# A change to a kernel

A Trainium2 kernel in Tile for eight cores. Each change is traced through the code before it is run; then its result is given, and at the end why.

## The inputs

From the reference program:

~~~python
D_MODEL = 1024
BATCH = 1
SEQ = 256
DEPTH = 2
DEC_BATCH = 1
DEC_SEQ = 1024
PAST_LEN = 512
GRID_W = 64
D_MIX = 2 * D_MODEL
A_INNER = D_MIX // 2
A_HEAD_DIM = 64
A_HEADS = A_INNER // A_HEAD_DIM
A_GROUPS = 4
A_HPG = A_HEADS // A_GROUPS
A_D_STATE = 128
A_GN = A_GROUPS * A_D_STATE
A_CONV = 4
A_CONV_CH = A_INNER + 2 * A_GN
A_CHUNK = 128
A_IN = A_INNER + A_CONV_CH + 2 * A_HEADS
B_CH = D_MIX // 2
B_CONV = 31
B_IN = 3 * B_CH
L0_IN = A_IN + B_IN
L0_OUT = A_INNER + B_CH
C_WIDTH = D_MIX
C_GROUPS = 16
C_GROUP_DIM = C_WIDTH // C_GROUPS
C_CHUNK = 128
L1_IN = 3 * C_WIDTH
ALPHA = (2 * DEPTH) ** 0.25
BETA = (8 * DEPTH) ** -0.25
LN_EPS = 1e-5
RMS_EPS = 1e-5
POS_BASE = 10000.0
kernel_name = "hybrid_ssd_conformer_gmlp_diffusion_step"
_first_inputs = setup_float32
_narrow_inputs = setup_float32
~~~

The reference program's inputs, by name, type and shape, before any split over the cores:

~~~text
x_prompt: bfloat16 [1, 256, 1024]
x_sample: bfloat16 [1, 1024, 1024]
state_ssd_fwd_l0: bfloat16 [1, 16, 64, 128]
state_ssd_bwd_l0: bfloat16 [1, 16, 64, 128]
c: bfloat16 [1, 1024]
c_ctx: bfloat16 [1024]
ada_w_l0: bfloat16 [1024, 3072]
ada_b_l0: bfloat16 [3072]
w_in_l0: bfloat16 [1024, 6176]
a_conv_w_l0: bfloat16 [4, 2048]
a_conv_b_l0: bfloat16 [2048]
a_dt_bias_f_l0: bfloat16 [16]
a_dt_bias_b_l0: bfloat16 [16]
a_log_f_l0: bfloat16 [16]
a_log_b_l0: bfloat16 [16]
a_d_l0: bfloat16 [16]
a_norm_w_l0: bfloat16 [1024]
b_conv_w_l0: bfloat16 [31, 1024]
b_conv_b_l0: bfloat16 [1024]
b_ln_g_l0: bfloat16 [1024]
b_ln_b_l0: bfloat16 [1024]
w_out_l0: bfloat16 [2048, 1024]
ln_g_l0: bfloat16 [1024]
ln_b_l0: bfloat16 [1024]
ada_w_l1: bfloat16 [1024, 3072]
ada_b_l1: bfloat16 [3072]
w_in_l1: bfloat16 [1024, 6144]
c_ln_g_l1: bfloat16 [2048]
c_ln_b_l1: bfloat16 [2048]
c_ws_l1: bfloat16 [16, 128, 128]
c_bs_l1: bfloat16 [16, 128]
w_out_l1: bfloat16 [2048, 1024]
ln_g_l1: bfloat16 [1024]
ln_b_l1: bfloat16 [1024]
~~~

## The kernel

This version passes the check below. Parts that the changes do not touch are left out, as marked.

~~~python
import numpy as np
from concourse import mybir
import concourse.bass as bass
import concourse.tile as tile
from concourse.libnrt import PhysicalAddress, logical_to_physical_core_id
from concourse.replica_groups import get_dma_mask_from_physical
BF = mybir.dt.bfloat16
F32 = mybir.dt.float32
ACT = mybir.ActivationFunctionType
OP = mybir.AluOpType
RG = [list(range(8))]
ALPHA = 4.0 ** 0.25
EPS = 1e-5
CORES = ("core_a", "core_b", "hbm")
def input_shard_spec():
    return {
        "ada_w_l0": (None, CORES),
        "ada_w_l1": (None, CORES),
        "ada_b_l0": (CORES,),
        "ada_b_l1": (CORES,),
        "state_ssd_fwd_l0": (None, CORES, None, None),
        "state_ssd_bwd_l0": (None, CORES, None, None),
# ... lines 23 to 30 left out
def _bf(a):
    import jax.numpy as jnp
    return np.asarray(jnp.asarray(a, dtype=jnp.float32).astype(jnp.bfloat16))
# ... lines 34 to 37 left out
    le = (i[:, None] <= i[None, :])
# ... lines 39 to 54 left out
def kernel(tc, ins, outs):
# ... lines 56 to 63 left out
    def after(inst, *prev, sync=True):
        cls = mybir.DependencyClass.Sync if sync else mybir.DependencyClass.NoSync
        for p in prev:
            if p is not None:
                tc.add_manual_dep(inst.ins, p.ins.name, mybir.DependencyInfo(cls, mybir.DependencyReason.DATA), reason="order")
    def W(name, cols, w):
        return ins[name].rearrange("(k p) n -> p k n", p=128)[:, :, cols:cols + w]
    from contextlib import ExitStack
    es = ExitStack()
    with es:
# ... lines 74 to 77 left out
        def ps(tag="mm", shape=(128, 512), dt=F32, bufs=3):
            return pp.tile(list(shape), dt, name=tag, tag=tag, bufs=bufs)
# ... lines 80 to 82 left out
        S_ = esS.enter_context(tc.sbuf_pool(name="ssd", bufs=3, reuse_waits="tile"))
# ... lines 84 to 87 left out
        adaw = [ap.tile([128, 8, 384], BF, name="adaw", tag="adaw") for l in range(1)]
        adab = [cp.tile([1, 384], BF, name=f"adab{l}") for l in range(2)]
        crow = cp.tile([16, 128], BF, name="crow")
        masks = cp.tile([128, 5, 128], BF, name="masks")
        M_GT, M_LT, M_LE, M_GE, EYE = (masks[:, m, :] for m in range(5))
        pos = ap.tile([80, 1024], BF, name="pos")
        post = ap.tile([128, 320], BF, name="post")
        dgb = xp.tile([128, 8, 4, 32], BF, name="dgb")
        upad = xp.tile([128, 1332], BF, name="upad")
        U4 = xp.tile([128, 4, 1328], BF, name="U4")
        hT = xp.tile([128, 8, 1280], BF, name="hT")
        w0 = xp.tile([128, 8, 900], BF, name="w0")
        raw = [xp.tile([128, 1288], BF, name=f"raw{j}") for j in range(3)]
        xsT = xp.tile([128, 1280], BF, name="xsT")
        dga = xp.tile([128, 12, 128], BF, name="dga")
# ... lines 103 to 106 left out
        def load_w0(m, eng):
            eng.dma_start(out=w0[:, :, 128 * m:128 * m + 128], in_=wsrc[:, :, bass.ds(offs[m], 128)])
        xpr = ins["x_prompt"].rearrange("o (c p) n -> p (o c) n", p=128)
        xsa = ins["x_sample"].rearrange("o (c p) n -> p (o c) n", p=128)
        xtg = [ap.tile([128, n, 1024], BF, name=f"xtok{i}", tag=f"xtok{i}") for i, n in enumerate((2, 4, 4))]
# ... lines 112 to 120 left out
        ones = cp.tile([128, 128], BF, name="ones")
        nc.vector.memset(ones[:], 1.0)
        vr = cp.tile([128, 128], BF, name="vr")
        nc.vector.memset(vr[:], 0.0)
        wbr = cp.tile([32, 128], BF, name="wbr")
        nc.vector.memset(wbr[:], 0.0)
        hrow = cp.tile([1, 10], BF, name="hrow")
        st_in = l0.tile([128, 2, 128], BF, name="st_in")
# ... lines 129 to 146 left out
        def smalls(n):
            for o_, i_ in small[:n]:
                q_.dma_start(out=o_, in_=i_)
            del small[:n]
# ... lines 151 to 166 left out
        sel_o = ap.tile([80, 128], BF, name="sel_o")
        q_.dma_start(out=pos[:], in_=pos_d[0:80, 0:1024])
        q_.dma_start(out=sel_o[:], in_=pos_d[0:80, bass.ds(1024 + pid * 128, 128)])
        o1024 = cp.tile([128, 128], BF, name="o1024")
        nc.vector.memset(o1024[:], 1.0 / 1024)
        o256 = cp.tile([128, 128], BF, name="o256")
        nc.vector.memset(o256[:], 1.0 / 256)
        zrow = cp.tile([1, 512], BF, name="zrow")
        nc.vector.memset(zrow[:], 0.0)
        csil = cp.tile([16, 128], BF, name="csil")
# ... lines 177 to 179 left out
        cT = cp.tile([128, 2, 8], BF, name="cT")
        nc.vector.tensor_copy(cT[:], pct[:].rearrange("p (c k) -> p c k", c=2))
        def adaln(l):
# ... lines 183 to 187 left out
            mine = cp.tile([128, 6], F32, name=f"amine{l}")
            nc.vector.tensor_copy(mine[:], pa[:])
            al = cp.tile([128, 8, 6], F32, name=f"aall{l}")
# ... lines 191 to 194 left out
            sc1 = cp.tile([128, 8, 2], F32, name=f"sc1_{l}")
# ... lines 196 to 199 left out
        def evac(out, in_):
            nev[0] += 1
            if nev[0] % 2:
                return nc.vector.tensor_copy(out, in_)
            return nc.scalar.activation(out, in_, ACT.Copy)
        sh0, sc0, ga0 = ada0
        TB = ((0, 256), (256, 512), (768, 512))
        def xT(gi):
            t0, n = TB[gi]
            if t0 == 0:
                for k in range(0, 8, 2):
                    p = ps(shape=(128, 2, 256))
                    for k2 in range(2):
                        for q in range(2):
                            nc.tensor.matmul(p[:, k2, 128 * q:128 * q + 128], xtg[0][:, q, 128 * (k + k2):128 * (k + k2) + 128], EYE, start=True, stop=True)
                    evac(hT[:, k:k + 2, 0:256], p[:])
                for k in range(8):
                    nc.vector.tensor_scalar(hT[:, k, 0:256], hT[:, k, 0:256], sc0[:, k, 0:1], sh0[:, k, 0:1], OP.mult, OP.add)
                return
            for k in range(8):
                p = ps()
                for q in range(n // 128):
                    nc.tensor.matmul(p[:, 128 * q:128 * q + 128], xtg[gi][:, q, 128 * k:128 * k + 128], EYE, start=True, stop=True)
                if k < 4:
                    r0 = (t0 - 256) // 64
                    pe = pq[:, 16 * k + r0:16 * k + r0 + 8].unsqueeze(2).broadcast_to([128, 8, 64])
                else:
                    pe = pq[:, 64 * k - 192:64 * k - 128].unsqueeze(1).broadcast_to([128, 8, 64])
                nc.vector.scalar_tensor_tensor(hT[:, k, t0:t0 + n].rearrange("p (r c) -> p r c", c=64), p[:].rearrange("p (r c) -> p r c", c=64),
                                               sc0[:, k, 1:2], pe, OP.mult, OP.add)
        pq = ap.tile([128, 320], F32, name="pq")
        for k in range(8):
            cs = slice(16 * k, 16 * k + 16) if k < 4 else slice(64 * k - 192, 64 * k - 128)
            nc.vector.tensor_scalar(pq[:, cs], post[:, cs], sc0[:, k, 1:2], sh0[:, k, 1:2], OP.mult, OP.add)
        xT(0)
        pv = ps("pcs", (128, 160), BF, bufs=2)
        nc.tensor.transpose(pv[:, 0:128], vr[:], EYE)
        nc.tensor.transpose(pv[:, 128:160], wbr[:], EYE[0:32, 0:32])
        vc = cp.tile([128, 160], F32, name="vc")
        nc.vector.tensor_copy(vc[:], pv[:])
        ph = ps("pcs", (128, 10), bufs=2)
        nc.tensor.matmul(ph[:], ones[0:1, :], hrow[:], start=True, stop=True)
        hb = cp.tile([128, 10], F32, name="hb")
        nc.vector.tensor_copy(hb[:], ph[:])
        aneg = l0.tile([128, 4], F32, name="aneg")
        ae = nc.scalar.activation(aneg[:], hb[:, 4:8], ACT.Exp)
        for k in range(12):
            nc.gpsimd.tensor_scalar(dga[:, k, :], EYE, vc[:, 32 + k:33 + k], None, OP.mult)
        dI = l0.tile([128, 2, 128], BF, name="dI")
        for h in range(2):
            nc.gpsimd.tensor_scalar(dI[:, h, :], EYE, hb[:, 8 + h:9 + h], None, OP.mult)
        q32 = cp.tile([128, 32], BF, name="q32")
        with nc.allow_low_precision("0/1"):
            nc.vector.tensor_reduce(q32[:], EYE.rearrange("p (b t) -> p t b", b=4), mybir.AxisListType.X, OP.add)
        wbh = cp.tile([128, 32], BF, name="wbh")
        nc.vector.tensor_scalar(wbh[:], vc[:, 128:160], 0.5, None, OP.mult)
        nc.gpsimd.tensor_tensor(dgb[:].rearrange("p k q c -> p (k q) c"), wbh[:].unsqueeze(2).broadcast_to([128, 32, 32]),
                                q32[:].unsqueeze(1).broadcast_to([128, 32, 32]), OP.mult)
        x0a = t1.tile([128, 8, 160], BF, name="xa")
        def own_tokens():
            for k0 in (0, 4):
                p = ps(shape=(128, 4, 128))
                for k in range(4):
                    cs = slice(128 * (k0 + k), 128 * (k0 + k) + 128)
                    nc.tensor.matmul(p[:, k, :], xo_s[:, cs], EYE, start=True, stop=False)
                    nc.tensor.matmul(p[:, k, :], pos[:, cs], sel_o[:], start=False, stop=True)
                nc.scalar.activation(x0a[:, k0:k0 + 4, 32:160], p[:], ACT.Copy, scale=ALPHA)
            p = ps(shape=(128, 8, 32))
            for k in range(8):
                nc.tensor.matmul(p[:, k, :], xo_p[:, 128 * k:128 * k + 128], EYE[0:32, 0:32], start=True, stop=True)
            nc.scalar.activation(x0a[:, :, 0:32], p[:], ACT.Copy, scale=ALPHA)
        def proj(m, t0, n):
            p = ps()
            for k in range(8):
                nc.tensor.matmul(p[:, 0:n], w0[:, k, 128 * m:128 * m + 128], hT[:, k, t0:t0 + n], start=(k == 0), stop=(k == 7))
            return p
        def a2a_view(t, t0, n):
            if t0 < 256:
                return t[:, t0 // 32:(t0 + n) // 32, 0:32]
            s = (t0 - 256) // 128
            return t[:, s:s + n // 128, 32:160]
        def tokv(p, t0, n):
            w = 32 if t0 < 256 else 128
            return p.rearrange("p (s f) -> p s f", f=w)
        RO = lambda t0: 2 + t0 if t0 < 256 else 260 + t0 - 256
        pdt = ps("pcs", (128, 10, 4), bufs=2)
        for j in range(3):
            nc.gpsimd.memset(raw[j][:, 0:2], 0.0)
            nc.gpsimd.memset(raw[j][:, 258:260], 0.0)
            nc.gpsimd.memset(raw[j][:, 1284:1288], 0.0)
        last_silu = []
        bcT = [l0.tile([128, 1280], BF, name=f"bct{j}") for j in (1, 2)]
        BT, CT = bcT
        xsB = l0.tile([128, 10, 256], BF, name="xsB")
        def in_proj(t0, n):
            for j in range(3):
                p = proj(3 + j, t0, n)
                nc.scalar.activation(raw[j][:, RO(t0):RO(t0) + n], p[:, 0:n], ACT.Copy)
            for c in range(t0 // 128, (t0 + n) // 128):
                for k in range(8):
                    nc.tensor.matmul(pdt[:, c, :], hT[:, k, 128 * c:128 * c + 128], w0[:, k, 896:900], start=(k == 0), stop=False)
                nc.tensor.matmul(pdt[:, c, :], ones[0:1, :], hrow[:, 0:4], start=False, stop=True)
        def conv4(t0, n):
            for j in range(3):
                p = ps()
                for k in range(4):
                    o = RO(t0) + k - 2
                    nc.tensor.matmul(p[:, 0:n], dga[:, 4 * j + k, :], raw[j][:, o:o + n], start=(k == 0), stop=(k == 3))
                last_silu.append(nc.scalar.activation((xsT, BT, CT)[j][:, t0:t0 + n], p[:, 0:n], ACT.Silu, bias=vc[:, 44 + j:45 + j]))
                after(last_silu[-1], spl, sync=False)
            nch = n // 128
            p = ps(shape=(128, 4, 256), dt=BF)
            for q in range(nch):
                for j in range(2):
                    nc.tensor.transpose(p[:, q, 128 * j:128 * j + 128], (xsT, BT)[j][:, t0 + 128 * q:t0 + 128 * q + 128], EYE)
            nc.vector.tensor_copy(xsB[:, t0 // 128:t0 // 128 + nch, :], p[:, 0:nch, :])
        UO = lambda t0: 16 + t0 if t0 < 256 else 288 + t0 - 256
        nc.gpsimd.memset(upad[:, 0:16], 0.0)
        nc.gpsimd.memset(upad[:, 272:288], 0.0)
        nc.gpsimd.memset(upad[:, 1312:1332], 0.0)
        gsrc = l0.tile([128, 8, 160], BF, name="gsrc")
        usrc = l0.tile([128, 8, 160], BF, name="usrc")
        uall = l0.tile([128, 8, 160], BF, name="uall")
        gall = l0.tile([128, 8, 160], BF, name="gall")
        sz = l0.tile([128, 1280], BF, name="sz")
        glu_th = []
        def tanh_of(p, n, late=True):
            th = sp.tile([128, 512], BF, name="th")
            t = nc.scalar.activation(th[:, 0:n], p[:, 0:n], ACT.Tanh, scale=0.5)
            if late:
                after(t, *last_silu, sync=False)
            else:
                glu_th.append(t)
            return th
        def zp(i):
            t0, n = TB[i]
            p = proj(6, t0, n)
            th = tanh_of(p, n)
            nc.vector.scalar_tensor_tensor(sz[:, t0:t0 + n], th[:, 0:n], 1.0, p[:, 0:n], OP.add, OP.mult)
        def glu(i):
            t0, n = TB[i]
            th = tanh_of(proj(1, t0, n), n, False)
            p = proj(0, t0, n)
            nc.vector.scalar_tensor_tensor(upad[:, UO(t0):UO(t0) + n], th[:, 0:n], 1.0, p[:, 0:n], OP.add, OP.mult)
        def shifts():
            for j in range(4):
                for q in range(4):
                    nc.sync.dma_start(out=U4[32 * j:32 * j + 32, q, :], in_=upad[32 * q:32 * q + 32, j:j + 1328])
        def conv31(i):
            t0, n = TB[i]
            p = ps()
            for k in range(8):
                o = UO(t0) + 4 * k - 15
                for q in range(4):
                    nc.tensor.matmul(p[32 * q:32 * q + 32, 0:n], dgb[:, k, q, :], U4[:, q, o:o + n], start=(k == 0), stop=(k == 7), tile_position=(0, 32 * q))
            nc.scalar.activation(a2a_view(usrc, t0, n), tokv(p[:, 0:n], t0, n), ACT.Identity, bias=vc[:, 47:48])
        def gatep(i):
            t0, n = TB[i]
            p = proj(2, t0, n)
            th = tanh_of(p, n)
            nc.vector.scalar_tensor_tensor(a2a_view(gsrc, t0, n), tokv(th[:, 0:n], t0, n), 1.0, tokv(p[:, 0:n], t0, n), OP.add, OP.mult)
        def a2a(d, s, stream):
            with tc.collective(replica_groups=RG, stream=stream, shared_outs=[d[:]], sems=1) as cc:
                inc = cc.remote_dma_broadcast_einops(d[:], s[:], remote_sem=cc.sems[0], rearrange="R p S f -> S p R f")
                cc.wait_inc(cc.sems[0], inc, acquire=[d[:]])
        xo = ap.tile([128, 2, 1024], BF, name="xtok0", tag="xtok0")
# ... lines 366 to 374 left out
        dt = l0.tile([128, 10, 4], F32, name="dt")
        spl = nc.scalar.activation(dt[:], pdt[:], ACT.Softplus)
        after(spl, ae, *glu_th, sync=False)
        dta = l0.tile([128, 10, 4], F32, name="dta")
        nc.vector.scalar_tensor_tensor(dta[:], dt[:], -1.0, aneg[:].unsqueeze(1).broadcast_to([128, 10, 4]), OP.mult, OP.mult)
        own_tokens()
        adaw.append(ap.tile([128, 8, 384], BF, name="adaw1", tag="adaw"))
# ... lines 382 to 384 left out
        def expand(src, nm):
            e = t1.tile([128, 8, 160], BF, name=nm)
            nc.vector.tensor_copy(e[:, :, 0:32], src[:, :, 0:1].broadcast_to([128, 8, 32]))
            nc.vector.tensor_copy(e[:, :, 32:160], src[:, :, 1:2].broadcast_to([128, 8, 128]))
            return e
        sh1, sc1, ga1 = ada1
        mg = t1.tile([128, 8, 2], F32, name="mg")
        mb = t1.tile([128, 8, 2], F32, name="mb")
        nc.gpsimd.tensor_tensor(mg[:], sc1[:], vc[:, 72:80].unsqueeze(2).broadcast_to([128, 8, 2]), OP.mult)
        nc.gpsimd.tensor_tensor(mb[:], sc1[:], vc[:, 80:88].unsqueeze(2).broadcast_to([128, 8, 2]), OP.mult)
        nc.gpsimd.tensor_tensor(mb[:], mb[:], sh1, OP.add)
        G0, G1, MG, MB = expand(ada0[2], "G0"), expand(ga1, "G1"), expand(mg, "MG"), expand(mb, "MB")
        for tb in TB:
# ... lines 398 to 400 left out
        wo0y = wop.tile([128, 8, 1024], BF, name="wo0y", tag="wo_y", bufs=1)
        wo0u = wop.tile([128, 8, 1024], BF, name="wo0u", tag="wo_u", bufs=1)
# ... lines 403 to 410 left out
        ws = l0.tile([128, 16, 128], BF, name="ws")
        nc.sync.dma_start(out=ws[:], in_=ins["c_ws_l1"].rearrange("g i j -> i g j"))
        wT = cp.tile([128, 16, 128], BF, name="wT")
        sb_ = cp.tile([128, 16, 160], BF, name="sbias")
        nc.sync.dma_start(out=sb_[:, :, 32:160], in_=ins["c_bs_l1"].rearrange("(o g) t -> o g t", o=1).broadcast_to([128, 16, 128]))
        wTp = cp.tile([128, 16, 32], BF, name="wTp")
        poff = (pid % 4) * 32
        def spatial_t():
            for q in range(2):
                p = ps("pcs", (128, 8, 128), BF, bufs=2)
                for b in range(8):
                    nc.tensor.transpose(p[:, b, :], ws[:, 8 * q + b, :], EYE)
                nc.scalar.activation(wT[:, 8 * q:8 * q + 8, :], p[:], ACT.Copy)
            nc.gpsimd.tensor_copy(wTp[:], wT[:, :, bass.ds(poff, 32)])
        def spatial_bias(prev):
            for q in range(4):
                p = ps("pcs", (128, 4, 128), bufs=2)
                nc.tensor.matmul(p[:], ones[:], wT[:, 4 * q:4 * q + 4, :], start=True, stop=True)
                for b in range(4 * q, 4 * q + 4):
                    after(nc.scalar.activation(ws[:, b, :], p[:, b - 4 * q, :], ACT.Copy, scale=vc[:, b:b + 1]), prev, sync=False)
                nc.gpsimd.tensor_tensor(sb_[:, 4 * q:4 * q + 4, 32:160], sb_[:, 4 * q:4 * q + 4, 32:160], ws[:, 4 * q:4 * q + 4, :], OP.add)
            nc.gpsimd.tensor_copy(sb_[:, :, 0:32], sb_[:, :, bass.ds(poff + 32, 32)])
        def rsqrt(out, v, pool):
            shp = list(v.shape)
            y = pool.tile(shp, F32, name="nwy", tag="nwy", bufs=2)
            a = pool.tile(shp, F32, name="nwa", tag="nwa", bufs=2)
            z = pool.tile(shp, F32, name="nwz", tag="nwz", bufs=2)
            I32 = mybir.dt.int32
            nc.vector.tensor_scalar(y[:].bitcast(I32), v.bitcast(I32), -0.5, float(0x5f3759df), OP.mult, OP.add)
            nc.vector.tensor_tensor(a[:], v, y[:], OP.mult)
            nc.vector.tensor_tensor(a[:], a[:], y[:], OP.mult)
            nc.vector.tensor_scalar(z[:], a[:], 0.375, -1.25, OP.mult, OP.add)
            nc.vector.tensor_tensor(a[:], z[:], a[:], OP.mult)
            nc.vector.scalar_tensor_tensor(out, a[:], 1.875, y[:], OP.add, OP.mult)
        mhalf = cp.tile([128, 1], F32, name="mhalf")
        nc.vector.memset(mhalf[:], -0.5)
        def rsqrt_col(out, v):
            return nc.gpsimd.tensor_tensor(out, v, mhalf[0:v.shape[0], :], OP.pow)
        def rsqrt_act(out, v, bias, pool):
            q = pool.tile(list(v.shape), F32, name="sqr", tag="nwa", bufs=2)
            i_ = nc.scalar.activation(q[:], v, ACT.Sqrt, bias=bias)
            with nc.allow_low_precision(reason="a bf16 factor of bf16 values"):
                nc.vector.reciprocal(out, q[:])
            return i_
        epsc = cp.tile([128, 2], F32, name="epsc")
        nc.vector.memset(epsc[:, 0:1], EPS)
        nc.vector.memset(epsc[:, 1:2], 4 * EPS)
        def rstd_mr(p, n, pool, act=False):
            m2 = pool.tile([128, n], F32, name="m2", tag="m2", bufs=2)
            nc.scalar.activation(m2[:], p[:, 0, :], ACT.Square)
            nc.vector.tensor_tensor(m2[:], p[:, 1, :], m2[:], OP.subtract)
            rstd = pool.tile([128, n], BF, name="rstd", tag="rstd", bufs=2)
            if act:
                nc.vector.tensor_scalar(m2[:], m2[:], 0.0, None, OP.max)
                last_sqrt.append(rsqrt_act(rstd[:], m2[:], epsc[:, 0:1], pool))
            else:
                nc.vector.tensor_scalar(m2[:], m2[:], 0.0, EPS, OP.max, OP.add)
                rsqrt(rstd[:], m2[:], pool)
            mr = pool.tile([128, n], BF, name="mr", tag="mr", bufs=2)
            nc.vector.tensor_tensor(mr[:], p[:, 0, :], rstd[:], OP.mult)
            return rstd, mr
        def bc(t, nb):
            return t[:].unsqueeze(1).broadcast_to([128, nb, t.shape[-1]])
        usq, uth, ub = usrc, usrc, uall
        uc = {}
        def u_stats():
            pst = ps("mm", (128, 2, 160))
            nc.tensor.matmul(pst[:], zrow[:, 0:128], zrow[:, 0:320], start=True, stop=True, skip_group_check=True)
            for b0 in (0, 4):
                nc.scalar.activation(usq[:, b0:b0 + 4, :], uall[:, b0:b0 + 4, :], ACT.Square)
                for t, src in ((0, uall), (1, usq)):
                    for b in range(b0, b0 + 4):
                        nc.tensor.matmul(pst[:, t, :], o1024[:], src[:, b, :], start=False, stop=(b == 7), skip_group_check=True)
            uc["p"] = pst
            hg = l0.tile([128, 16], F32, name="hg")
            nc.gpsimd.tensor_scalar(hg[:], vc[:, 48:64], 0.5, None, OP.mult)
            uc["hg"] = hg
        def u_rstd():
            uc["r"] = rstd_mr(uc["p"], 160, S_)
        def u_norm(h):
            bs, hg = slice(4 * h, 4 * h + 4), uc["hg"]
# ... lines 492 to 494 left out
            for b in range(4 * h, 4 * h + 4):
                if b % 2:
                    nc.scalar.activation(ub[:, b, :], ub[:, b, :], ACT.Identity, scale=hg[:, b:b + 1], bias=hg[:, 8 + b:9 + b])
                else:
                    nc.gpsimd.tensor_scalar(ub[:, b, :], ub[:, b, :], hg[:, b:b + 1], hg[:, 8 + b:9 + b], OP.mult, OP.add)
            nc.scalar.activation(uth[:, bs, :], ub[:, bs, :], ACT.Tanh)
            nc.vector.tensor_tensor(ub[:, bs, :], ub[:, bs, :], gall[:, bs, :], OP.mult)
            nc.vector.tensor_scalar(uth[:, bs, :], uth[:, bs, :], 1.0, 0.5, OP.add, OP.mult)
            nc.vector.tensor_tensor(ub[:, bs, :], ub[:, bs, :], uth[:, bs, :], OP.mult)
        def accs_of(groups, n, tags):
            accs = []
            for (b0, nb), (tag, bufs) in zip(groups, tags):
                p = pp.tile([128, nb, n], F32, name="acc", tag=tag, bufs=bufs)
                nc.tensor.matmul(p[:], zrow[:, 0:128], zrow[:, 0:n * nb], start=True, stop=True, skip_group_check=True)
                accs.append((p, b0, nb))
            return accs
        def accumulate(accs, wo, kin, a0, c0, n, last):
            for (p, b0, nb) in accs:
                for i, (kt, kk, wk) in enumerate(kin):
                    for b in range(nb):
                        nc.tensor.matmul(p[:, b, a0:a0 + n], wo[:, wk, 128 * (b0 + b):128 * (b0 + b) + 128], kt[:, kk, c0:c0 + n],
                                         start=False, stop=(last and i == len(kin) - 1), skip_group_check=True)
        ypart = l0.tile([128, 10, 128], BF, name="ypart")
        ysrc = l0.tile([128, 8, 160], BF, name="ysrc")
        hfin = l0.tile([128, 2, 128], BF, name="hfin")
        pst = ps("pcs", (128, 2, 128), BF, bufs=2)
        for d in range(2):
            nc.tensor.transpose(pst[:, d, :], st_in[:, d, :], EYE)
        H, Hb = [None, None], [None, None]
        seen = set()
        last_exp, last_sqrt = [], []
        def unit(d, c):
# ... lines 527 to 531 left out
            if c == (2, 9)[d]:
                H[d] = S_.tile([128, 128], F32, name="H", tag=f"H{d}")
                nc.vector.tensor_copy(H[d][:], pst[:, d, :])
                Hb[d] = S_.tile([128, 128], BF, name="Hb", tag=f"Hb{d}")
                nc.vector.tensor_copy(Hb[d][:], pst[:, d, :])
            rh = S_.tile([128, 2, 128], BF, name="rh", tag="rh", bufs=7)
            nc.gpsimd.tensor_tensor(rh[:], masks[:, 2 + d, :].unsqueeze(1).broadcast_to([128, 2, 128]),
                                    dta[:, c, 2 * d:2 * d + 2].unsqueeze(2).broadcast_to([128, 2, 128]), OP.mult)
            p = ps("le", (128, 2, 2, 128), bufs=2)
            nc.tensor.matmul(p[:, 0], M_GT if d == 0 else M_LT, rh[:], start=True, stop=True)
            nc.tensor.matmul(p[:, 1], ones[:], rh[:], start=True, stop=True)
            LE = S_.tile([128, 2, 2, 128], BF, name="LE", tag="LE")
# ... lines 544 to 547 left out
            cbm = S_.tile([128, 128], BF, name="cbm", tag="cbm")
            nc.vector.tensor_tensor(cbm[:], pcs[:, 0, :], masks[:, 2 + d, :], OP.mult)
            M = S_.tile([128, 2, 128], BF, name="M", tag="M")
            nc.vector.tensor_tensor(M[:], LE[:, 0], cbm[:].unsqueeze(1).broadcast_to([128, 2, 128]), OP.mult)
            ce = S_.tile([128, 2, 128], BF, name="ce", tag="ce")
            nc.vector.tensor_tensor(ce[:], LE[:, 1], CT[:, cs].unsqueeze(1).broadcast_to([128, 2, 128]), OP.mult)
            xs_c = xsB[:, c, 0:128].rearrange("p (h f) -> p h f", h=2)
            xd = S_.tile([128, 2, 64], BF, name="xd", tag="xd")
            nc.gpsimd.tensor_tensor(xd[:], xs_c, dt[:, c, 2 * d:2 * d + 2].unsqueeze(2).broadcast_to([128, 2, 64]), OP.mult)
            need_state = not (c == last[1])
            if need_state:
                xdd = S_.tile([128, 2, 64], BF, name="xdd", tag="xdd")
                nc.gpsimd.tensor_tensor(xdd[:], xd[:], LE[:, 0, :, e_col].unsqueeze(2).broadcast_to([128, 2, 64]), OP.mult)
                nc.tensor.matmul(pcs[:, 1, :], xsB[:, c, 128:256], xdd[:].rearrange("p h f -> p (h f)"), start=True, stop=True)
            py = ps("py", (128, 128), bufs=1)
            second = c in seen
            seen.add(c)
            if second:
                nc.tensor.matmul(py[:], EYE, ypart[:, c, :], start=True, stop=True, skip_group_check=True)
            for h in range(2):
                o = py[64 * h:64 * h + 64, :]
# ... lines 569 to 576 left out
            if need_state:
                Hn = S_.tile([128, 128], F32, name="H", tag=f"H{d}")
                if H[d] is None:
                    nc.vector.tensor_copy(Hn[:], pcs[:, 1, :])
                else:
                    for h in range(2):
                        hs = slice(64 * h, 64 * h + 64)
                        nc.vector.scalar_tensor_tensor(Hn[:, hs], H[d][:, hs], LE[:, 1, h, e_col:e_col + 1], pcs[:, 1, hs], OP.mult, OP.add)
                if c == last[0]:
                    nc.gpsimd.tensor_copy(hfin[:, d, :], Hn[:])
                else:
                    Hb[d] = S_.tile([128, 128], BF, name="Hb", tag=f"Hb{d}")
                    nc.scalar.activation(Hb[d][:], Hn[:], ACT.Copy)
                H[d] = Hn
        def gate_y(c0, n):
            t0, n = 128 * c0, 128 * n
            nc.vector.tensor_tensor(a2a_view(ysrc, t0, n), tokv(ypart[:].rearrange("p c t -> p (c t)")[:, t0:t0 + n], t0, n),
                                    tokv(sz[:, t0:t0 + n], t0, n), OP.mult)
# ... lines 595 to 604 left out
        for d in range(2):
            nc.tensor.transpose(pf[:, d, :], hfin[:, d, :], EYE)
        hmine = l0.tile([128, 2, 128], BF, name="hmine")
        nc.scalar.activation(hmine[:], pf[:], ACT.Copy)
        accs = []
        def wo0_u(h):
            if not accs:
                accs.extend(accs_of(((0, 3), (3, 3), (6, 2)), 160, [("mm", 3)] * 3))
            accumulate(accs, wo0u, [(uall, k, k) for k in range(4 * h, 4 * h + 4)], 0, 0, 160, False)
# ... lines 614 to 620 left out
        yall = l0.tile([128, 8, 160], BF, name="yall")
        hall = t1.tile([128, 8, 256], BF, name="hall")
        with tc.collective(replica_groups=RG, stream="s2", shared_outs=[yall[:], hall[:]], sems=2) as cc:
            inc = cc.remote_dma_broadcast_einops(yall[:], ysrc[:], remote_sem=cc.sems[0], rearrange="R p S f -> S p R f")
            cc.wait_inc(cc.sems[0], inc, acquire=[yall[:]])
            ysent = cc.last_trigger
            inc = cc.remote_dma_broadcast_einops(hall[:], hmine[:].rearrange("p d n -> p (d n)"), remote_sem=cc.sems[1], repeat="R p f -> S p R f")
            cc.wait_inc(cc.sems[1], inc, acquire=[hall[:]])
        esx.close()
        w1p = es.enter_context(tc.sbuf_pool(name="w1v", bufs=1, side="right", reuse_waits="tile"))
        w1g = es.enter_context(tc.sbuf_pool(name="w1g", bufs=1, side="right", reuse_waits="tile"))
        w1 = [None] * 3
        last_w1 = [None]
        def load_w1(b, pool, behind=None, free=0, step=1):
            w1[b] = pool.tile([128, 8, 2048], BF, name=f"w1_{b}", tag=f"w1_{b}", bufs=1)
            for k in range(8):
                for c in range(0, 2048, 2048 // step):
                    cs = slice(c, c + 2048 // step)
                    d_ = nc.sync.dma_start(out=w1[b][:, k, cs], in_=s1[:, k, 2048 * b + c:2048 * b + c + 2048 // step])
                    if k >= free:
                        after(d_, behind)
                    last_w1[0] = d_
        load_w1(1, w1p)
        load_w1(2, w1g, ysent, 3)
        wo0_u(1)
        def load_wo1(h, behind=None, qs=range(8), sync=True):
            if wo1[h] is None:
                wo1[h] = wop.tile([128, 8, 1024], BF, name=f"wo1{h}", tag=("wo_u", "wo_y")[h], bufs=1)
            for q in qs:
                after(nc.sync.dma_start(out=wo1[h][:, q, :], in_=so1[:, 8 * h + q, :]), behind, sync=sync)
        wo1 = [None, None]
        ysq, yn = gall, yall
        yfirst = nc.vector.tensor_tensor(ysq[:, 0:4, :], yall[:, 0:4, :], yall[:, 0:4, :], OP.mult)
        nc.scalar.activation(ysq[:, 4:8, :], yall[:, 4:8, :], ACT.Square)
        pyv = ps("le", (128, 160), bufs=2)
        for b in range(2):
            for q in range(4):
                pyl = nc.tensor.matmul(pyv[32 * q:32 * q + 32, :], o256[:, 0:32], ysq[:, 2 * q + b, :], start=(b == 0), stop=(b == 1), tile_position=(0, 32 * q))
        warm = S_.tile([1, 2], BF, name="warm", bufs=1)
        after(nc.scalar.activation(warm[:, 0:1], zrow[:, 0:1], ACT.Sqrt), *last_exp[-2:], sync=False)
        yr = S_.tile([128, 160], BF, name="yr", bufs=1)
        ysqrt = rsqrt_act(yr[:], pyv[:], epsc[:, 1:2], S_)
        spatial_t()
        spatial_bias(ysqrt)
        for gg in range(2):
            p = ps("le", (128, 2, 160), bufs=2)
            for q in range(2):
                o = 64 * gg + 32 * q
                nc.tensor.matmul(p[:, q, :], EYE[:, o:o + 1].broadcast_to([128, 128]), yr[:], start=True, stop=True)
            nc.vector.tensor_tensor(yn[:, 4 * gg:4 * gg + 4, :].rearrange("p (g b) t -> p g b t", g=2), yall[:, 4 * gg:4 * gg + 4, :].rearrange("p (g b) t -> p g b t", g=2),
                                    p[:].unsqueeze(2).broadcast_to([128, 2, 2, 160]), OP.mult)
        def resid(accs, a0, x_res, G, c0, n):
            r = t1.tile([128, 8, n], BF, name="r", tag="r", bufs=2)
            sq = t1.tile([128, 8, n], BF, name="sq", tag="sq", bufs=1)
            pst = ps("le", (128, 2, n), bufs=2)
            nc.tensor.matmul(pst[:], zrow[:, 0:128], zrow[:, 0:2 * n], start=True, stop=True, skip_group_check=True)
            for (p, b0, nb) in accs:
                bs = slice(b0, b0 + nb)
                nc.vector.tensor_tensor(r[:, bs, :], p[:, :, a0:a0 + n], G[:, bs, c0:c0 + n], OP.mult)
                nc.vector.tensor_tensor(r[:, bs, :], r[:, bs, :], x_res[:, bs, c0:c0 + n], OP.add)
                nc.scalar.activation(sq[:, bs, :], r[:, bs, :], ACT.Square)
                for b in range(b0, b0 + nb):
                    nc.tensor.matmul(pst[:, 0, :], o1024[:], r[:, b, :], start=False, stop=(b == 7), skip_group_check=True)
                for b in range(b0, b0 + nb):
                    nc.tensor.matmul(pst[:, 1, :], o1024[:], sq[:, b, :], start=False, stop=(b == 7), skip_group_check=True)
            return (r, *rstd_mr(pst, n, t1, True))
        h1 = t1.tile([128, 8, 160], BF, name="h1")
        x1a = t1.tile([128, 8, 160], BF, name="xb")
        lnga = t1.tile([128, 16], F32, name="lnga")
        nc.gpsimd.tensor_scalar(lnga[:], vc[:, 72:88], ALPHA, None, OP.mult)
        HALVES = ((0, 96), (96, 64))
        def layer0_acc(c0, n):
            accumulate(accs, wo0y, [(yn, k, k) for k in range(8)], c0, c0, n, True)
        def layer0_out(c0, n):
            xh, rstd, mr = resid(accs, c0, x0a, G0, c0, n)
            for bs in (slice(0, 4), slice(4, 8)):
                nc.vector.tensor_tensor(xh[:, bs, :], xh[:, bs, :], bc(rstd, 4), OP.mult)
                nc.vector.tensor_tensor(xh[:, bs, :], xh[:, bs, :], bc(mr, 4), OP.subtract)
                nc.vector.tensor_tensor(h1[:, bs, c0:c0 + n], xh[:, bs, :], MG[:, bs, c0:c0 + n], OP.mult)
                nc.vector.tensor_tensor(h1[:, bs, c0:c0 + n], h1[:, bs, c0:c0 + n], MB[:, bs, c0:c0 + n], OP.add)
            for k in range(8):
                nc.gpsimd.tensor_scalar(x1a[:, k, c0:c0 + n], xh[:, k, :], lnga[:, k:k + 1], lnga[:, 8 + k:9 + k], OP.mult, OP.add)
        load_wo1(0, ysent, range(4))
        layer0_acc(*HALVES[0])
        layer0_out(*HALVES[0])
        layer0_acc(*HALVES[1])
        esS.close()
        es0.close()
        w1q = es.enter_context(tc.sbuf_pool(name="w1q", bufs=1, side="right", reuse_waits="tile"))
        l1 = es.enter_context(tc.sbuf_pool(name="l1", bufs=1, reuse_waits="tile"))
        load_w1(0, w1q, yfirst, step=2)
        load_wo1(0, last_w1[0], range(4, 8), False)
        pvp = ps("py", (128, 512), bufs=1)
        for k in range(8):
            for b in range(4):
                nc.tensor.matmul(pvp[32 * b:32 * b + 32, :], h1[:, k, 0:32], w1[1][:, k, 512 * b:512 * b + 512], start=(k == 0), stop=(k == 7),
                                 tile_position=(0, 32 * b))
        layer0_out(*HALVES[1])
        bst = l1.tile([128, 6], F32, name="bst")
        nc.vector.bn_stats(bst[:], pvp[:])
        mvp = l1.tile([128, 2], F32, name="mvp")
        nc.vector.bn_aggr(mvp[:], bst[:])
        mm2 = l1.tile([128, 2], F32, name="mm2")
        nc.vector.tensor_copy(mm2[:, 0:1], mvp[:, 0:1])
        nc.vector.scalar_tensor_tensor(mm2[:, 1:2], mvp[:, 0:1], mvp[:, 0:1], mvp[:, 1:2], OP.mult, OP.add)
        qs = l1.tile([128, 4, 32], F32, name="qs")
        nc.vector.tensor_scalar(qs[:], q32[:].unsqueeze(1).broadcast_to([128, 4, 32]), 0.25, None, OP.mult)
        pq = ps("le", (128, 2), bufs=2)
        nc.tensor.matmul(pq[:], qs[:].rearrange("p b t -> p (b t)"), mm2[:], start=True, stop=True)
        mq = l1.tile([128, 2], F32, name="mq")
        nc.vector.tensor_copy(mq[:], pq[:])
        vq = l1.tile([128, 2], F32, name="vq")
        nc.vector.tensor_tensor(vq[:, 0:1], mq[:, 0:1], mq[:, 0:1], OP.mult)
        nc.vector.tensor_tensor(vq[:, 0:1], mq[:, 1:2], vq[:, 0:1], OP.subtract)
        nc.vector.tensor_scalar(vq[:, 0:1], vq[:, 0:1], 0.0, EPS, OP.max, OP.add)
        rsqrt_col(vq[:, 1:2], vq[:, 0:1])
        vhp = l1.tile([128, 512], BF, name="vhp")
        nc.vector.tensor_scalar(vhp[:], pvp[:], mq[:, 0:1], vq[:, 1:2], OP.subtract, OP.mult)
        vdram = nc.dram_tensor("vprompt", [8 * 128 * 512], BF)
        vd = vdram[:]
        vmine = nc.dram_tensor("vmine", [128 * 512], BF)
        nc.scalar.dma_start(out=vmine[:].rearrange("(p f) -> p f", p=128), in_=vhp[:])
        with tc.collective(replica_groups=RG, stream="s3", shared_outs=[vd], sems=1) as cc:
            inc = cc.remote_dma_broadcast_einops(vd, vmine[:], remote_sem=cc.sems[0], repeat="R c -> S (R c)")
            cc.wait_inc(cc.sems[0], inc, acquire=[vd])
            vsent = cc.last_trigger
        vp = l1.tile([128, 4, 512], BF, name="vp")
# ... lines 748 to 756 left out
        ug = l1.tile([128, 16, 160], BF, name="ug")
        def gates(c0, n, lo=0, hi=16):
            for b0 in range(lo, hi, 4):
                pg = ps("pcs", (128, 4, n), bufs=2)
                for b in range(4):
                    for k in range(8):
                        nc.tensor.matmul(pg[:, b, :], w1[2][:, k, 128 * (b0 + b):128 * (b0 + b) + 128], h1[:, k, c0:c0 + n], start=(k == 0), stop=(k == 7))
                after(nc.scalar.activation(ug[:, b0:b0 + 4, c0:c0 + n], pg[:], ACT.Silu), *last_sqrt[-1:], sync=False)
        gates(*HALVES[0], 0, 8)
        vh = l1.tile([128, 2048], BF, name="vh")
        pvs = []
        bs4 = l1.tile([128, 4, 6], F32, name="bs4")
        for b in range(4):
            p = ps() if b < 3 else ps("le", bufs=2)
            for k in range(8):
                nc.tensor.matmul(p[:], h1[:, k, 32:160], w1[1][:, k, 512 * b:512 * b + 512], start=(k == 0), stop=(k == 7))
            nc.vector.bn_stats(bs4[:, b, :], p[:])
            pvs.append(p)
        mvs = l1.tile([128, 2], F32, name="mvs")
        nc.vector.bn_aggr(mvs[:], bs4[:].rearrange("p b s -> p (b s)"))
        rs_ = l1.tile([128, 2], F32, name="rs_")
        nc.vector.tensor_scalar(rs_[:, 1:2], mvs[:, 1:2], EPS, None, OP.add)
        vrs = rsqrt_col(rs_[:, 0:1], rs_[:, 1:2])
        nc.vector.scalar_tensor_tensor(rs_[:, 1:2], mvs[:, 0:1], -1.0, rs_[:, 0:1], OP.mult, OP.mult)
        for b in range(4):
            hs = slice(512 * b, 512 * b + 512)
            if b % 2:
                nc.scalar.activation(vh[:, hs], pvs[b][:], ACT.Identity, scale=rs_[:, 0:1], bias=rs_[:, 1:2])
            else:
                nc.vector.tensor_scalar(vh[:, hs], pvs[b][:], mvs[:, 0:1], rs_[:, 0:1], OP.subtract, OP.mult)
        gates(*HALVES[0], 8, 16)
        ss = l1.tile([128, 16, 160], BF, name="ss")
        for i in range(4):
            p = ps("le", (128, 4, 128), bufs=2)
            for b in range(4):
                gi = 4 * i + b
                nc.tensor.matmul(p[:, b, :], vh[:, 128 * gi:128 * gi + 128], wT[:, gi, :], start=True, stop=True)
            for gi in range(4 * i, 4 * i + 4):
                nc.vector.scalar_tensor_tensor(ss[:, gi, 32:160], p[:, gi - 4 * i, :], vc[:, 104 + gi:105 + gi], sb_[:, gi, 32:160], OP.mult, OP.add)
        psp = ps("py", (128, 16, 32), bufs=1)
        for gi in range(16):
            nc.tensor.matmul(psp[:, gi, :], vp[:, gi // 4, 128 * (gi % 4):128 * (gi % 4) + 128], wTp[:, gi, :], start=True, stop=True)
        nc.vector.tensor_tensor(ss[:, :, 0:32], psp[:], vc[:, 104:120].unsqueeze(2).broadcast_to([128, 16, 32]), OP.mult)
        nc.vector.tensor_tensor(ss[:, :, 0:32], ss[:, :, 0:32], sb_[:, :, 0:32], OP.add)
        def u_proj(c0, n):
            nb = 4 if n > 64 else 8
            for b0 in range(0, 16, nb):
                pu = ps("mm", (128, nb, n))
                bs, cs = slice(b0, b0 + nb), slice(c0, c0 + n)
                for b in range(nb):
                    for k in range(8):
                        nc.tensor.matmul(pu[:, b, :], w1[0][:, k, 128 * (b0 + b):128 * (b0 + b) + 128], h1[:, k, cs], start=(k == 0), stop=(k == 7))
                nc.vector.tensor_tensor(ug[:, bs, cs], pu[:], ug[:, bs, cs], OP.mult)
                nc.vector.tensor_tensor(ug[:, bs, cs], ug[:, bs, cs], ss[:, bs, cs], OP.mult)
        fs = w1p.tile([112, 2, 8, 1024], BF, name="fs", tag="w1_1", bufs=1)
        fsa, fsb = fs[:, 0], fs[0:48, 1]
        for t_ in (fsa, fsb):
            for q in range(8):
                after(nc.gpsimd.memset(t_[:, q, :].bitcast(F32), 0.0), vrs)
        LG = l1.tile([128, 2, 1024], BF, name="LG")
        for j, nm in enumerate(("ln_g_l1", "ln_b_l1")):
            after(nc.scalar.dma_start(out=LG[:, j, :], in_=ins[nm].rearrange("(o n) -> o n", o=1).broadcast_to([128, 1024])), vsent)
        def finish(c0, n, d, stores, tags, ttags, stream):
            ac = accs_of(((0, 4), (4, 4)) if n > 64 else ((0, 6), (6, 2)), n, tags)
            parts = ((0, 0, 4), (1, 0, 4)) if n > 64 else ((0, 0, 4), (1, 0, 2), (1, 2, 2))
            pts = [pp.tile([128, 4, 128], F32, name="pt", tag=tag, bufs=bufs) for (tag, bufs) in ttags]
            for pt in pts:
                nc.tensor.matmul(pt[:], zrow[:, 0:128], zrow[:, 0:512], start=True, stop=True, skip_group_check=True)
            for k in range(8):
                nc.tensor.matmul(pts[k // 4][0:n, k % 4, :], x1a[:, k, c0:c0 + n], EYE, start=False, stop=True, skip_group_check=True)
            r = t1.tile([128, 8, n], BF, name="r", tag="r", bufs=2)
            bst = l1.tile([n, len(parts), 6], F32, name=f"bst{c0}")
            pj = 0
            for h, (p, b0, nb) in enumerate(ac):
                for w in range(2):
                    accumulate(ac[h:h + 1], wo1[w], [(ug, 8 * w + k, k) for k in range(8)], 0, c0, n, w == 1)
                nc.vector.tensor_tensor(r[:, b0:b0 + nb, :], p[:], G1[:, b0:b0 + nb, c0:c0 + n], OP.mult)
                for k in range(b0, b0 + nb):
                    nc.tensor.matmul(pts[k // 4][0:n, k % 4, :], r[:, k, :], EYE, start=False, stop=True, skip_group_check=True)
                while pj < len(parts) and 4 * parts[pj][0] + parts[pj][1] + parts[pj][2] <= b0 + nb:
                    pi, k0, nk = parts[pj]
                    nc.vector.bn_stats(bst[:, pj, :], pts[pi][0:n, k0:k0 + nk].rearrange("p k f -> p (k f)"))
                    pj += 1
            mv = l1.tile([n, 2], F32, name=f"mv{c0}")
            nc.vector.bn_aggr(mv[:], bst[:].rearrange("p b s -> p (b s)"))
            rs = l1.tile([n, 3], F32, name=f"rs{c0}")
            nc.vector.tensor_scalar(rs[:, 2:3], mv[:, 1:2], EPS, None, OP.add)
            rsqrt_col(rs[:, 0:1], rs[:, 2:3])
            f = l1.tile([n, 1024], BF, name=f"f{c0}")
            pf = [pt[0:n].rearrange("p k f -> p (k f)") for pt in pts]
            lo, hi = slice(0, 512), slice(512, 1024)
            nc.vector.scalar_tensor_tensor(f[:, lo], pf[0], mv[:, 0:1], LG[0:n, 0, lo], OP.subtract, OP.mult)
            nc.vector.scalar_tensor_tensor(rs[:, 1:2], mv[:, 0:1], -1.0, rs[:, 0:1], OP.mult, OP.mult)
            nc.scalar.activation(f[:, hi], pf[1], ACT.Identity, scale=rs[:, 0:1], bias=rs[:, 1:2])
            nc.vector.scalar_tensor_tensor(f[:, lo], f[:, lo], rs[:, 0:1], LG[0:n, 1, lo], OP.mult, OP.add)
            nc.vector.tensor_tensor(f[:, hi], f[:, hi], LG[0:n, 0, hi], OP.mult)
            nc.vector.tensor_tensor(f[:, hi], f[:, hi], LG[0:n, 1, hi], OP.add)
            for w, a, z in stores:
                nc.scalar.dma_start(out=w[:, 0], in_=f[a:z])
            dh = [d[:, :, lo], d[:, :, hi]]
            with tc.collective(replica_groups=RG, stream=stream, shared_outs=dh, sems=2) as cc:
                for arm in tc.SwitchCoreId([mybir.EngineType.Pool], n=128):
                    rank = arm.logical % 8
                    phys = [logical_to_physical_core_id(arm.logical - rank + r_, arm.node_id_4, trn_type="TRN2") for r_ in range(8)]
                    tgt = PhysicalAddress.from_phys(phys[0], node_id=arm.node_id_4)
                    masks_ = [get_dma_mask_from_physical(p_, phys[0]) for p_ in phys]
                    if rank == 0:
                        cc.wait_entry_barrier(synchronizes=[d])
                    for e_, cs in enumerate((lo, hi)):
                        if rank == 0:
                            cc.wait_inc(cc.sems[e_], sum(bin(m_).count("1") for m_ in masks_[1:]), acquire=[dh[e_]])
                        else:
                            cc.remote_dma(d[:, rank, cs], f[:, cs], remote_sem=cc.sems[e_], pid=tgt.pnc, routing_id=tgt.rid, dma_engine_mask=masks_[rank])
            for cs in (lo, hi):
                for w, a, z in stores:
                    nc.sync.dma_start(out=w[:, 1:8, cs], in_=d[a:z, 1:8, cs])
        o1 = outs[1].rearrange("o (r p) f -> p (o r) f", r=8)
        gates(*HALVES[1])
        u_proj(*L1H[0])
        finish(0, 112, fsa, [(outs[0].rearrange("o (r p) f -> p (o r) f", r=8), 0, 32), (o1[0:80], 32, 112)], [("mm", 3)] * 2, [("le", 2)] * 2, "f0")
        u_proj(*L1H[1])
        finish(112, 48, fsb, [(o1[80:128], 0, 48)], [("mm", 3), ("pcs", 2)], [("pcs", 2), ("py", 1)], "f1")
~~~

## The check

Each version is built for the chip and then run in the instruction-level simulator with its race detector on. The run must end, and the outputs must be finite and agree with the reference within bounds. A version can fail by a data race, a semaphore race, a deadlock, NaN or inf, wrong values, a read of memory that it has not written, or a refusal by the build. The simulator fills memory that was never written with NaN and refuses most reads of bytes that still belong to an earlier tile. Tile gives a tile its slot at its first write; tiles of one tag take their slots in the order in which the code first writes them, while other ready work may be reordered; a deadlock over slots is found when the kernel is built.

## Change 1, to the kernel above

~~~diff
--- before.py
+++ after.py
@@ -840,8 +840,7 @@
             mv = l1.tile([n, 2], F32, name=f"mv{c0}")
             nc.vector.bn_aggr(mv[:], bst[:].rearrange("p b s -> p (b s)"))
             rs = l1.tile([n, 3], F32, name=f"rs{c0}")
-            nc.vector.tensor_scalar(rs[:, 2:3], mv[:, 1:2], EPS, None, OP.add)
-            rsqrt_col(rs[:, 0:1], rs[:, 2:3])
+            nc.gpsimd.tensor_scalar(rs[:, 0:1], mv[:, 1:2], EPS, -0.5, OP.add, OP.pow)
             f = l1.tile([n, 1024], BF, name=f"f{c0}")
             pf = [pt[0:n].rearrange("p k f -> p (k f)") for pt in pts]
             lo, hi = slice(0, 512), slice(512, 1024)
~~~

### Trace

1. The diff has one hunk, inside `finish`. It removes the VectorE add `nc.vector.tensor_scalar(rs[:, 2:3], mv[:, 1:2], EPS, None, OP.add)` and the call `rsqrt_col(rs[:, 0:1], rs[:, 2:3])`, which was a GpSimd `tensor_tensor` with `OP.pow` against `mhalf`. It adds one GpSimd `tensor_scalar` that reads `mv[:, 1:2]`, applies `EPS` by add and -0.5 by pow, and writes `rs[:, 0:1]`. The tiles are `mv` and `rs` of pool `l1`, both F32 in SBUF. No PSUM bank, semaphore, tag or shape changes.

2. Who writes the input? `nc.vector.bn_aggr(mv[:], ...)` fills both columns of `mv`, `[n, 2]`, just before. In the first call n = 112, in the second n = 48. Column 1 is the variance, as the removed line also took it. The new instruction reads n partitions by one element, written under the same name, so the read is of written bytes.

3. Is the cross-engine order kept? The producer `bn_aggr` is on VectorE and the new reader is on GpSimd. Tile tracks accesses per tile and emits the semaphore for a RAW pair. Previously the GpSimd pow waited on the VectorE add into `rs[:, 2:3]`; now it waits on `bn_aggr`. The dependence follows from the operand `mv[:, 1:2]`, so no hand-written edge is lost. The removed lines carried no `after`.

4. Who reads the result? `nc.vector.scalar_tensor_tensor(rs[:, 1:2], mv[:, 0:1], -1.0, rs[:, 0:1], OP.mult, OP.mult)`, the Identity activation with `scale=rs[:, 0:1]`, and the later `f[:, lo]` line with `rs[:, 0:1]`. All three come after the new write in program order and name column 0, which the new line writes over all n rows. The VectorE write to `rs[:, 1:2]` is to a disjoint column.

5. Does anything still read `rs[:, 2:3]`? In `finish` the only reader was the removed `rsqrt_col` call. Column 2 is now never written and never read, so what its bytes hold reaches no instruction. The activation takes only columns 0 and 1.

6. Does `rs` still get its slot properly? Its first write moves from VectorE to GpSimd. The names are `rs0` and `rs112`, each a separate tile in pool `l1` with bufs=1, so no rotating tag is shared and there is no earlier tile of the tag to wait for. The pool space is unchanged because the shape `[n, 3]` stands.

7. Is the operand legal on GpSimd? The rule in the Trainium skill's PSUM page is that GpSimd cannot touch PSUM. `mv` and `rs` are both `l1` tiles in SBUF, so this is met. The scalars are immediates, EPS = 1e-5 and -0.5, needing no pointer operand. Two-op `tensor_scalar` on GpSimd already appears with add as the second operation in `u_norm`: `nc.gpsimd.tensor_scalar(ub[:, b, :], ub[:, b, :], hg[:, b:b + 1], ..., OP.mult, OP.add)`. The operation `OP.pow` already runs on GpSimd in `rsqrt_col`, as a `tensor_tensor`. Whether pow is accepted as the second operation of a GpSimd `tensor_scalar` the Trainium skill does not say; both parts are printed, their combination is not.

8. Is the value the same? By hand, with variance v: the first operation gives v + 1e-5, the second gives (v + 1e-5) ** -0.5. The old route stored v + 1e-5 as F32 and raised it to `mhalf` = -0.5. The operand order of pow is in0 to the scalar, base then exponent, matching `rsqrt_col`'s `out, v, mhalf`. The dtype is F32 in and out, so no low-precision check is raised. The variance from `bn_aggr` is non-negative up to rounding, and the old path had no clamp either, so the base stays positive.

9. Does the new neighbour on GpSimd matter? Around it on that queue come the collective's Pool arms and the earlier memsets of `fsa` and `fsb`, which were put behind `vrs`. In `finish` the pow sat at this same point of the queue before, so the count of GpSimd instructions is the same: one out, one in. The collective of "f0" needs `f`, which needs `rs`; the second call's instruction is written after that collective, as its pow was. No cycle arises. As for consecutive Pool instructions, the skill's GPSIMD page warns of reads of partitions another core wrote; here `mv` is written by VectorE, so a semaphore wait applies.

10. `mhalf` remains used by `rsqrt_col(vq[:, 1:2], vq[:, 0:1])` and `rsqrt_col(rs_[:, 0:1], rs_[:, 1:2])`, so it is not orphaned.

11. Weighing: the riskiest new access is the GpSimd read of `mv[:, 1:2]` straight from VectorE's `bn_aggr`, closed by the tracked dependence on `mv`. The remaining doubt is the build's acceptance of pow as second operation there. The forecast is a pass, with a refusal by the build as the likeliest alternative.

Verdict before the run: it passes the check (chance of passing: 88 in 100).

### Result

The version was refused by the build.

~~~text
AssertionError: tensor_scalar on nc.gpsimd: op0=add and op1=pow must each be one of bypass, add, subtract, mult, max, min, is_equal, is_gt, is_ge, is_le, is_lt, the Pool engine's TENSOR_SCALAR op set (neuron-cc: NCC_IXCG966 "Instruction engine check failed (Pool)"; a bit-vector op pair is a Vector-engine-only form there, NCC_IBIR766). not_equal and the bit-vector ops run on nc.vector.tensor_scalar; divide, pow, mod and abs_max on neither engine's tensor_scalar
~~~

## Trying a fix

Step 7 left this combination open; the build refuses it. The message names op0=add and op1=pow in a tensor_scalar on nc.gpsimd. Add is in the printed set, pow is not, and neither engine's tensor_scalar takes pow. The line that change 1 added to `finish` sets it off; no other printed tensor_scalar uses `OP.pow`. A repair can give the power to the tensor_tensor form in `rsqrt_col`, which passed before. The add can stay on GpSimd, as the change moved it there, with `rs[:, 2:3]` holding the sum between the two instructions. Restoring the VectorE add would undo more than the fault needs.

~~~diff
--- before.py
+++ after.py
@@ -841,5 +841,6 @@
             nc.vector.bn_aggr(mv[:], bst[:].rearrange("p b s -> p (b s)"))
             rs = l1.tile([n, 3], F32, name=f"rs{c0}")
-            nc.gpsimd.tensor_scalar(rs[:, 0:1], mv[:, 1:2], EPS, -0.5, OP.add, OP.pow)
+            nc.gpsimd.tensor_scalar(rs[:, 2:3], mv[:, 1:2], EPS, None, OP.add)
+            rsqrt_col(rs[:, 0:1], rs[:, 2:3])
             f = l1.tile([n, 1024], BF, name=f"f{c0}")
             pf = [pt[0:n].rearrange("p k f -> p (k f)") for pt in pts]
~~~

GpSimd's tensor_scalar now carries only add, and pow runs in the tensor_tensor form of the passing kernel. Both Pool instructions start at partition 0 over the same 112 or 48 partitions, so each Q7 core reads only what it wrote, and Tile tracks the pair on `rs`. The third column of `rs` already exists, so no space total changes. The one new risk is an extra Pool instruction before each final collective, with no cycle through it. Chance of passing: 95 in 100.

The patched version passed the check.

The run confirms that `OP.add` alone in GpSimd's `tensor_scalar`, with pow in `rsqrt_col`, builds and passes the check; the patched version was not run on a chip. The patch cures the fault and gives up the single fused instruction, keeping the add off VectorE. The forecast's "each Q7 core reads only what it wrote" holds for `rs` only: VectorE writes `mv` and `mhalf`.

## Why change 1 failed

The deciding rule comes from the build's message: each operation of a GpSimd `tensor_scalar` has to be in that instruction's own accepted set. Before the change, GpSimd reached the power through `nc.gpsimd.tensor_tensor(out, v, mhalf[0:v.shape[0], :], OP.pow)`, a different instruction with the exponent held in a tile, and that kept these lines legal. No order of events, value or memory space plays a part.

On a chip. The build refuses this version, so no program exists and nothing reaches a chip.

The trace in hindsight. Step 7 stopped short. It noted that `OP.pow` "already runs on GpSimd in `rsqrt_col`, as a `tensor_tensor`" and that `u_norm` has a two-operation GpSimd `tensor_scalar` ending in add, and it left their combination open. Step 11 named a refusal by the build as the likeliest alternative, yet forecast a pass at 88. That weight rested on the unverified assumption that an operation legal in `tensor_tensor` is also legal in `tensor_scalar` on the same engine.

The printed code gave a hint, though no proof. The constant exponent is materialised with `nc.vector.memset(mhalf[:], -0.5)` and read through a `tensor_tensor`, where an immediate would have been shorter. The GpSimd `tensor_scalar` calls printed in the kernel use only mult and add, and the printed VectorE ones use only mult, add, subtract and max. That should have lowered the chance well under 88.

The statements on readers and writers in steps 2 to 6 hold against the code. The patched version keeps the add on GpSimd and passes, so moving it off VectorE was sound; only the fused power was not.

To carry over. When a change moves an operation from `tensor_tensor` into a `tensor_scalar` immediate, check that operation against the accepted set of that instruction on that engine; its use in `tensor_tensor` on GpSimd shows nothing about `tensor_scalar`, where pow is refused on VectorE as well as on GpSimd. The same holds for any operation that is new to an instruction on its engine, as the message's accepted set belongs to GpSimd's `tensor_scalar` alone.
